# A change to a kernel

A Trainium2 kernel in Tile. Each change is traced through the code before it is run; then its result is given, and at the end why.

## The inputs

From the reference program:

~~~python
D_MODEL = 1024
BATCH = 1
SEQ = 1024
DEPTH = 1
DEC_BATCH = 1
DEC_SEQ = 32
PAST_LEN = 512
CHUNK = 64
N_HEADS = 16
HEAD_DIM = 64
ATTN_WIDTH = N_HEADS * HEAD_DIM
CONV_WIDTH = D_MODEL
CONV_K = 31
CONV_HIST = CONV_K - 1
Q_BLOCK = 128
EPS = 1e-6
OFF_Q = 0
OFF_K = OFF_Q + ATTN_WIDTH
OFF_V = OFF_K + ATTN_WIDTH
OFF_F = OFF_V + ATTN_WIDTH
OFF_GA = OFF_F + N_HEADS
OFF_UA = OFF_GA + ATTN_WIDTH
OFF_UB = OFF_UA + CONV_WIDTH
OFF_GB = OFF_UB + CONV_WIDTH
OFF_MA = OFF_GB + CONV_WIDTH
OFF_MB = OFF_MA + D_MODEL
IN_WIDTH = OFF_MB + D_MODEL
kernel_name = "fox_conformer_gated_hybrid_step"
_drawn_inputs = setup_inputs
def setup_inputs(seed: int = 0) -> dict:
    key = jax.random.key(seed)
    ks = jax.random.split(key, 20)
    nrm = lambda k, shape, scale: jax.random.normal(k, shape, jnp.float32) * scale
    return {
        "x_prompt": nrm(ks[0], (BATCH, SEQ, D_MODEL), 1.0),
        "x_sample": nrm(ks[1], (DEC_BATCH, DEC_SEQ, D_MODEL), 1.0),
        "cache_k": nrm(ks[2], (DEPTH, DEC_BATCH, PAST_LEN, N_HEADS, HEAD_DIM), 1.0),
        "cache_v": nrm(ks[3], (DEPTH, DEC_BATCH, PAST_LEN, N_HEADS, HEAD_DIM), 1.0),
        "cache_logf": jax.nn.log_sigmoid(nrm(ks[4], (DEPTH, DEC_BATCH, PAST_LEN, N_HEADS), 1.0) + 2.5),
        "state_conv": nrm(ks[5], (DEPTH, DEC_BATCH, CONV_HIST, CONV_WIDTH), 0.5),
        "norm_g": 1.0 + nrm(ks[6], (DEPTH, D_MODEL), 0.02),
        "w_in": nrm(ks[7], (DEPTH, D_MODEL, IN_WIDTH), D_MODEL ** -0.5),
        "b_f": jax.random.uniform(ks[8], (DEPTH, N_HEADS), jnp.float32, 1.0, 4.0),
        "q_g": 1.0 + nrm(ks[9], (DEPTH, HEAD_DIM), 0.02),
        "k_g": 1.0 + nrm(ks[10], (DEPTH, HEAD_DIM), 0.02),
        "w_dw": nrm(ks[11], (DEPTH, CONV_K, CONV_WIDTH), CONV_K ** -0.5),
        "b_dw": nrm(ks[12], (DEPTH, CONV_WIDTH), 0.02),
        "ln_g": 1.0 + nrm(ks[13], (DEPTH, CONV_WIDTH), 0.02),
        "ln_b": nrm(ks[14], (DEPTH, CONV_WIDTH), 0.02),
        "w_pa": nrm(ks[15], (DEPTH, ATTN_WIDTH, D_MODEL), ATTN_WIDTH ** -0.5),
        "w_pb": nrm(ks[16], (DEPTH, CONV_WIDTH, D_MODEL), CONV_WIDTH ** -0.5),
        "w_out": nrm(ks[17], (DEPTH, D_MODEL, D_MODEL), D_MODEL ** -0.5),
    }
def setup_inputs(seed=0):
    import zlib
    import numpy as np
    out = dict(_drawn_inputs(seed))
    spreads = {}
    factors = {'cache_logf': 6.42, 'q_g': 8.0, 'b_dw': 7.667, 'ln_g': 8.0, 'ln_b': 8.0}
    for name, (base, spread) in spreads.items():
        noise = np.random.default_rng([zlib.crc32(name.encode()), seed]).standard_normal(out[name].shape)
        drawn = base * np.exp(spread * noise) if base else spread * noise
        out[name] = __import__('jax').numpy.asarray(drawn.astype(out[name].dtype))
    for name, factor in factors.items():
        out[name] = (out[name] * factor).astype(out[name].dtype)
    return out
~~~

## The kernel

This version passes the check below. Parts that the changes do not touch are left out, as marked.

~~~python
from contextlib import ExitStack
import numpy as np
import concourse.bass as bass
import concourse.tile as tile
from concourse import mybir
F32 = mybir.dt.float32
F32R = mybir.dt.float32r
BF16 = mybir.dt.bfloat16
AF = mybir.ActivationFunctionType
ALU = mybir.AluOpType
AX = mybir.AxisListType
D = 1024
T = 1024
TS = 32
TT = T + TS
PAST = 512
H = 16
HD = 64
KT = 8
CH = 352
KC = 31
EPS = 1e-6
UW = 30 + T + 30 + TS
CW = T + 30 + TS
LNO = ((0,), (1, 2), (3,), (4, 5), (6,), (7,), ())
LNEXP = "natural_log_exp_and_others"
NFILL = 16
R_U, R_V, R_T, R_S, R_A = 0.3, 0.25, 0.26, 0.1, 0.3
HB = 264
HT = 2 * HB
SPILL = 4
NWARM = 46
SAT = (2, 6, 10, 14)
SKEYS = PAST + TS
VC = 260
GROUPS = ("ua", "ub", "ga", "ma", "k", "q", "gb", "mb")
OUTW = ("pb", "pa", "out")
WIDX = {(g, f): i * 8 + f for i, g in enumerate(GROUPS + OUTW) for f in range(8)}
V_NG, V_BDW, V_LNG, V_LNB, V_QG, V_KG, V_WDW, V_BF = 0, 8, 16, 24, 32, 33, 34, 282
NV = 298
# ... lines 41 to 44 left out
def build(tc, xT, xt, wv, wf, ckT, cv, clT, stT, vec, cst, yT, kT, vO, lfO, cpT, csT):
    nc = tc.nc
    es = ExitStack()
    PS = bass.MemoryType.PSUM
    def pool(name, bufs=1, stack=es, **kw):
        return stack.enter_context(tc.tile_pool(name=name, bufs=bufs, reuse_waits="tile", **kw))
    dram = es.enter_context(tc.tile_pool(name="scr", bufs=1, space=bass.MemoryType.DRAM))
# ... lines 52 to 54 left out
    s_vs = dram.tile([TS, D], F32, name="s_vs")
    s_aq = dram.tile([H, 4, T], F32, name="s_aq")
    s_ak = dram.tile([H, 4, T], F32, name="s_ak")
    s_cs = dram.tile([H, SKEYS], F32, name="s_cs")
    s_g = {g: dram.tile([8, 128, TT], F32, name=f"s_{g}") for g in ("ma", "mb", "ga", "gb")}
    s_ya = dram.tile([8, 128, TT], F32, name="s_ya")
    s_y = dram.tile([8, 128, TT], F32, name="s_y")
    s_o = dram.tile([8, 128, TT], F32, name="s_o")
    s_u = dram.tile([8, 128, UW], F32, name="s_u")
    s_x = dram.tile([2, 128, 4, HT], F32, name="s_x")
    cp = pool("cp")
    lnp = pool("lnp")
    mean = lnp.tile([128, TT], F32, name="mean")
    rstd = lnp.tile([128, TT], F32, name="rstd")
    rawp = []
    wps = []
    def f32(ap):
        return ap.bitcast(F32)
    def load_raw(key, offset=2000):
        with tc.high_priority(offset=offset):
            rawp.append(rawp.pop(0))
            raw = rawp[-1].tile([128, KT, 128], F32, name="raw", tag="raw", bufs=1)
            nc.sync.dma_start(raw, wf[WIDX[key]])
        return raw
    def split_w(raw, offset=2000):
        with tc.high_priority(offset=offset):
            wps.append(wps.pop(0))
# ... lines 82 to 97 left out
    chores = []
    pace = {"tick": 0, "n": 0, "rate": 0.0, "credit": 0.0}
    def later(n, fn):
        pace["n"] += 1
        late.append((pace["tick"] + n, pace["n"], fn))
        late.sort(key=lambda e: e[:2])
    def beat():
        pace["tick"] += 1
        while late and late[0][0] <= pace["tick"]:
            late.pop(0)[2]()
        if taps or chores:
            pace["credit"] += pace["rate"]
        while pace["credit"] >= 0 and (taps or chores):
            if chores:
                cost, fn = chores.pop(0)
                fn()
            else:
                cost = taps.pop(0)() or 1.0
            pace["credit"] -= cost
# ... lines 117 to 136 left out
    def proj(*a):
        for _ in steps(*a):
            pass
    xp = pool("xp")
    xh = xp.tile([128, KT, TT], F32R, name="xh", tag="h")
    xl = xp.tile([128, KT, TT], F32R, name="xl", tag="l")
    X = lambda kt, sl: xh[:, kt, sl]
    XL = lambda kt, sl: xl[:, kt, sl]
    pps = ExitStack()
    pq = pool("pq", 1, stack=pps, space=PS)
    pjA = pool("pjA", 4, stack=pps, space=PS)
    class Banks:
        n = 0
        def tile(self, *a, **k):
            self.n += 1
            return (pq if self.n % 5 == 4 else pjA).tile(*a, **k)
    pj = Banks()
    st = pool("st", 2, stack=pps, space=PS)
    tr = pool("tr", 1, stack=pps, space=PS)
    pcv = ExitStack()
    cvp = pool("cvp", 2, stack=pcv, side="right")
    pwp = ExitStack()
    wps.append(pool("wp", 2, stack=pwp, side="right"))
    rawp.append(wps[0])
# ... lines 161 to 163 left out
    def pump(n):
        for _ in range(min(n, len(taps))):
            taps.pop(0)()
    PCS = ((0, T, 0), (T + 30, TS, T))
    sides = {}
    def shift_of(y):
        shift = cvp.tile([128, TT], F32, name="shift", bufs=1)
        ones = vp.tile([128, 128], F32, name="ones", bufs=1)
# ... lines 172 to 179 left out
        sides["shift"] = shift
# ... lines 181 to 183 left out
    def from_shift(f, y):
        shift = sides["shift"]
        for o, n, a in PCS:
            nc.vector.tensor_sub(y[:, o:o + n], y[:, o:o + n], shift[:, a:a + n])
    def into_sums(f, y):
# ... lines 189 to 199 left out
        if f == 7:
            sides["ready"] = True
    def sums(f):
        return [lambda: from_shift(f, sides["y", f]), lambda: into_sums(f, sides["y", f])]
# ... lines 204 to 206 left out
    def conv_taps(f):
        def tap(i):
            u = us[f]
            w = vec_t[:, V_WDW + f * KC + i:V_WDW + f * KC + i + 1]
            if i == 0:
                y = sides["y", f] = cvp.tile([128, CW], F32, name="y", tag="y")
                nc.scalar.activation(y, u[:, 0:CW], AF.Identity, bias=vcol(V_BDW, f), scale=w)
                return 0.1
            y = sides["y", f]
            t = nc.vector.scalar_tensor_tensor(y, u[:, i:i + CW], w, y, op0=ALU.mult, op1=ALU.add)
            if "attention" in sides:
                tc.keep_in_program_order(t)
            if i == KC - 1:
                kept(f, y)
                sides["done", f] = True
# ... lines 222 to 230 left out
    def pieces(o, n):
        if o + n <= T:
            return ((slice(0, n), slice(30 + o, 30 + o + n)),)
        return ((slice(0, T - o), slice(30 + o, 30 + T)), (slice(T - o, n), slice(60 + T, 60 + T + TS)))
    def u_tile(f, u=None):
        if u is None:
            while f > 1 and ("done", f - 2) not in sides:
# ... lines 238 to 250 left out
    def u_steps(f, pj):
        u = u_tile(f)
        def ev_ub(c, sl, ps):
            for a, b in pieces(c * CH, CH):
                nc.scalar.copy(u[:, b], ps[:, a])
            if c == 2:
                for b in (slice(30, 30 + T), slice(60 + T, 60 + T + TS)):
                    sides["sigmoid"] = nc.scalar.activation(u[:, b], u[:, b], AF.Sigmoid)
# ... lines 259 to 261 left out
        for g, ev in (("ub", ev_ub), ("ua", ev_ua)):
            for _ in steps((g, f), X, XL, pj, ev):
                yield
        u_done(f)
    def u_proj(*a, **k):
        for _ in u_steps(*a, **k):
            pass
    xi = ExitStack()
    xip = pool("xip", 1, stack=xi, side="right")
    vec_t = cp.tile([128, NV], F32, name="vec_t")
    cst_t = xip.tile([128, NCST], F32, name="cst_t")
    xtok = {}
    def load_tok(t):
        r = min(128, TT - 128 * t)
        xtok[t] = xip.tile([128, D], F32, name="xtok", tag="xtok", bufs=9)
        nc.sync.dma_start(xtok[t][:r], xt[128 * t:128 * t + r, :])
    order = ExitStack()
    E = mybir.EngineType
    order.enter_context(tc.manual_schedule(engines={E.PE, E.DVE, E.Activation}))
    raws = [xip.tile([128, KT, 128], F32, name="raw0", tag="raw0", bufs=2) for _ in range(2)]
    with tc.high_priority(offset=9000):
# ... lines 283 to 285 left out
        nc.sync.dma_start(raws[0], wf[WIDX["ub", 0]])
        nc.sync.dma_start(vec_t, vec)
        nc.sync.dma_start(raws[1], wf[WIDX["ua", 0]])
# ... lines 289 to 293 left out
        warm = tr.tile([128, 512], F32, name="warm", tag="tr")
        for i in range(NWARM):
            nc.tensor.matmul(warm[:, :256], idle[:, :128], idle[:, :256], start=(i == 0), stop=(i == NWARM - 1))
    def vcol(base, f):
        return vec_t[:, base + f:base + f + 1]
    eps_t = cp.tile([128, 1], F32, name="eps_t")
    nc.vector.memset(eps_t, EPS)
    ident = cp.tile([128, 128], F32, name="ident")
    smask = cp.tile([128, TS], F32, name="smask")
    cmask = cp.tile([128, 128], F32, name="cmask")
    bones = cp.tile([128, 128], F32R, name="bones", tag="ob")
# ... lines 305 to 311 stand in the diff
    nc.scalar.preload_act_table_set(LNEXP)
    def newton(out, v, y):
        nc.vector.tensor_mul(out, y, y)
        nc.vector.scalar_tensor_tensor(out, out, -0.5, v, op0=ALU.mult, op1=ALU.mult)
        nc.vector.scalar_tensor_tensor(out, out, 1.5, y, op0=ALU.add, op1=ALU.mult)
    half = slice(0, D // 2), slice(D // 2, D)
    rows = lambda t: min(128, TT - 128 * t)
    def squares(t, act=True, sl=slice(0, D), acc=None):
        r = rows(t)
        acc = rs9[:r, t:t + 1] if acc is None else acc
        sq = xip.tile([128, D], F32, name="sq", tag="sq", bufs=2)[:r, sl]
# ... lines 323 to 325 left out
        else:
            nc.vector.scalar_tensor_tensor(sq, x, 1.0, x, op0=ALU.mult, op1=ALU.mult, accum_out=acc)
    def root(t0, nt):
        rs = rs9[:, t0:t0 + nt]
        v, y = [xip.tile([128, 4], F32, name=f"n4{i}", tag=f"n4{i}", bufs=2)[:, :nt] for i in range(2)]
        nc.vector.tensor_scalar(v, rs, 1.0 / D, EPS, op0=ALU.mult, op1=ALU.add)
        nc.scalar.activation(y, v, AF.Ln)
        nc.scalar.activation(y, y, AF.Exp, scale=-0.5)
        return lambda: newton(rs, v, y)
    def scale(t, h, pool=False):
        r = rows(t)
        x, f = xtok[t][:r, half[h]], rs9[:r, t:t + 1]
        if pool:
            nc.gpsimd.tensor_scalar(x, x, f, 1.0, op0=ALU.mult, op1=ALU.mult)
        else:
            nc.vector.tensor_scalar(x, x, f, None, op0=ALU.mult)
    behind = []
    def x_split(c, ws, u, jobs):
        o, n = XCH[c]
        sl = slice(o, o + n)
        pss = [pj.tile([128, 512], F32, name="pj", tag="pj") for _ in range(2)]
# ... lines 347 to 358 left out
        for kt in range(KT):
            pt = tr.tile([128, 512], F32, name="ptx", tag="tr") if kt % 3 == 2 else st.tile([128, 512], F32, name="ptx", tag="st")
            for j in range((n + 127) // 128):
                r = min(128, n - 128 * j)
                nc.tensor.transpose(pt[:, 128 * j:128 * j + r],
                                    xtok[o // 128 + j][:r, 128 * kt:128 * kt + 128], ident[:r, :r])
            nc.scalar.mul(xh[:, kt, sl], pt[:, :n], vcol(V_NG, kt))
            nc.vector.scalar_tensor_tensor(xl[:, kt, sl], pt[:, :n], vcol(V_NG, kt), f32(xh[:, kt, sl]),
                                           op0=ALU.mult, op1=ALU.subtract)
            for job in jobs.get(kt, ()):
                job()
            behind.append(lambda kt=kt: project(kt))
            if len(behind) > 2:
                behind.pop(0)()
    nc.vector.tensor_copy(ident, cst_t[:, C_ID:C_ID + 128])
    u0 = u_tile(0)
    ua0 = xip.tile([128, TT], F32, name="ua0")
    ws0 = [[xip.tile([128, KT, 128], F32R, name=a, tag=a, bufs=2) for a in ("wh0", "wl0")] for _ in range(2)]
# ... lines 377 to 379 left out
    def low(i, p, eng):
        ks = slice(*WSP[p])
        eng.tensor_sub(ws0[i][1][:, ks, :], raws[i][:, ks, :], f32(ws0[i][0][:, ks, :]))
    part = cp.tile([128, 1], F32, name="part")
    squares(0)
    squares(1, sl=half[0])
    squares(1, False, half[1], part)
    nc.vector.tensor_add(rs9[:, 1:2], rs9[:, 1:2], part)
    step = root(0, 2)
    high(0, 0)
    step()
    scale(0, 0)
    scale(1, 0, True)
    scale(1, 1, True)
    scale(0, 1)
    high(1, 0)
    low(0, 0, nc.vector)
    steps_of = {}
    def rooted(t0, nt):
        steps_of[t0] = root(t0, nt)
    def consts():
        nc.vector.tensor_copy(smask, cst_t[:, C_SM:C_SM + TS])
        nc.vector.tensor_copy(cmask, cst_t[:, C_CM:C_CM + 128])
        nc.vector.tensor_copy(bones, cst_t[:, C_BO:C_BO + 128])
        nc.vector.tensor_scalar(qg8, vec_t[:, V_QG:V_QG + 1], 0.125, None, op0=ALU.mult)
    plan.extend([("ub", 1), ("ua", 1)] + [("v", c) for c in range(4)] + [("ub", 2), ("ua", 2), ("ub", 3), ("ua", 3)])
    V, G = nc.vector, nc.gpsimd
    x_split(0, ws0, u0, {
        0: [lambda: low(1, 0, V), lambda: high(0, 1), lambda: low(0, 1, G)],
        1: [lambda: high(1, 1), lambda: low(1, 1, V), lambda: high(0, 2), lambda: low(0, 2, G)],
        2: [lambda: high(1, 2), lambda: low(1, 2, G), lambda: squares(2)],
        3: [lambda: squares(3), lambda: squares(4, False)],
        4: [lambda: rooted(2, 3)],
        5: [lambda: steps_of[2](), lambda: scale(2, 0), lambda: scale(3, 0, True), lambda: scale(4, 0)],
        6: [lambda: scale(3, 1, True), lambda: scale(2, 1)],
        7: [lambda: scale(4, 1)]})
    x_split(1, ws0, u0, {
# ... lines 417 to 420 left out
        4: [lambda: steps_of[5](), lambda: scale(5, 0), lambda: scale(6, 0, True)],
        5: [lambda: scale(7, 0), lambda: scale(8, 0), lambda: scale(6, 1, True)],
        6: [lambda: scale(5, 1), lambda: scale(7, 1)],
        7: [lambda: scale(8, 1)]})
# ... lines 425 to 427 left out
    xi.close()
    u_done(0)
    z = cp.tile([128, 9, H], F32, name="z")
    nc.vector.memset(z, 0.0)
    pvw = ExitStack()
    vp = pool("vp", 2, stack=pvw, side="right")
    xsm = vp.tile([128, KT, TS], F32, name="xsm", bufs=1)
    nc.vector.tensor_add(xsm, f32(xh[:, :, T:]), f32(xl[:, :, T:]))
    def split_v(c):
        wh2, wl2, raws2 = [], [], []
        for hf in range(2):
            with tc.high_priority(offset=1500):
                raw = vp.tile([128, 4, VC], F32, name="vraw", tag="vraw", bufs=2)
                nc.sync.dma_start(raw, wv[c, :, hf * 4:hf * 4 + 4, :])
                wh = vp.tile([128, 4, VC], F32R, name="vwh", tag="vwh", bufs=4)
                nc.scalar.copy(wh, raw)
                wl = vp.tile([128, 4, VC], F32R, name="vwl", tag="vwl", bufs=4)
                for k in (0, 2):
                    nc.gpsimd.tensor_sub(wl[:, k:k + 2, :], raw[:, k:k + 2, :], f32(wh[:, k:k + 2, :]))
            wh2.append(wh)
            wl2.append(wl)
            raws2.append(raw)
        def running():
# ... lines 451 to 455 left out
            pace["credit"] -= 1.3
            later(4, lambda: gathered(ps))
        def gathered(ps):
            v4 = vp.tile([TS, 4, VC], F32, name="v4", tag="v4", bufs=1)
            for j in range(4):
                nc.scalar.copy(v4[:, j, :], ps[32 * j:32 * j + 32, :VC])
            vs = vp.tile([TS, VC], F32, name="vs", tag="vs", bufs=1)
            nc.vector.tensor_reduce(vs, v4.rearrange("p j n -> p n j"), axis=AX.X, op=ALU.add)
            nc.vector.tensor_copy(z[:TS, 8, 4 * c:4 * c + 4], vs[:, 256:])
            nc.sync.dma_start(vO[T:, 256 * c:256 * c + 256], vs[:, :256])
            nc.sync.dma_start(s_vs[:, 256 * c:256 * c + 256], vs[:, :256])
        later(14, running)
        return wh2, wl2
    pace["rate"] = R_U
    u_proj(1, pj)
    for c in range(4):
        if c == 2:
            while ("done", 0) not in sides:
                pump(1)
            def shifted():
                shift_of(sides["y", 0])
                taps[:0] = sums(0)
            later(6, shifted)
        pace["rate"] = R_V
        wh2, wl2 = split.pop(("v", c))
        for t in range(8):
# ... lines 482 to 492 left out
            vf = vp.tile([128, 256], F32, name="vf", tag="vf", bufs=6)
            nc.scalar.copy(vf, ps[:, :256])
            nc.scalar.copy(z[:, t, 4 * c:4 * c + 4], ps[:, 256:260])
            nc.sync.dma_start(vO[t * 128:t * 128 + 128, 256 * c:256 * c + 256], vf)
            nc.sync.dma_start(s_v[t, :, 256 * c:256 * c + 256], vf)
    pvw.close()
# ... lines 499 to 507 stand in the diff
        nc.scalar.copy(dst[0][:, j, :], t)
        nc.vector.tensor_sub(dst[1][:, j, :], t, f32(dst[0][:, j, :]))
    def t_build(j):
        b11, b12, b22 = [tm.tile([128, HT], F32, name=a, tag=a) for a in ("b11", "b12", "b22")]
        t1 = t1f[:, j, :]
        def joined(b, k, s):
# ... lines 514 to 519 left out
        return [lambda: nc.vector.tensor_add(b11, f32(xh[:, j, LO]), f32(xl[:, j, LO])),
                lambda: nc.vector.tensor_sub(t1, b11, b12),
                lambda: (nc.vector.tensor_sub(b12, b12, b22), nc.scalar.copy(t3[0][:, j, :], b12)),
                lambda: (nc.vector.tensor_add(b22, b22, t1), nc.scalar.copy(t2[0][:, j, :], b22)),
                lows,
                lambda: nc.vector.tensor_sub(t2[1][:, j, :], b22, f32(t2[0][:, j, :])),
                lambda: (nc.vector.tensor_sub(b11, b11, b22), parts(t4, j, b11))]
# ... lines 527 to 538 stand in the diff
    W = {}
    S0 = [0]
    def at(t, fn):
        later(t - pace["tick"], fn)
    def raws_of(i):
        if i >= NP:
            return
        g, f, g2, f2 = pairs[i]
        with tc.high_priority(offset=2500):
            w = W[i] = {}
            for a, key in (("a", (g, f)), ("b", (g2, f2))):
                w[a] = pw.tile([128, KT, 128], F32, name="raw" + a, tag="raw" + a, bufs=2)
# ... lines 551 to 553 left out
    def w_sum(i, dst, x, y, own=None):
        w = W[i]
        if own:
            w[dst] = pw.tile([128, 4, 128], F32, name=own, tag=own)
# ... lines 558 to 560 left out
    def w_split(i, k):
        raw = W[i][PROD[k][0]]
        with tc.high_priority(offset=2000):
            wh = pw.tile([128, 4, 128], F32R, name="swh", tag="swh", bufs=4)
            nc.scalar.copy(wh, raw)
            wl = pw.tile([128, 4, 128], F32R, name="swl", tag="swl", bufs=4)
            nc.gpsimd.tensor_sub(wl, raw, f32(wh))
        W[i][k] = wh, wl
    def prepare(i):
        if i >= NP:
            return
        s = S0[0] + i * BP
        at(s - 30, lambda: w_sum(i, "s1", "a21", "a22", "s1"))
        at(s - 27, lambda: w_sum(i, "s2", "s1", "a11", "s2"))
        at(s - 24, lambda: w_sum(i, "s3", "a11", "a21"))
        at(s + 23, lambda: w_sum(i, "s4", "s2", "a12"))
        for k in range(7):
            at(s + 8 * k - LEAD, lambda k=k: w_split(i, k))
    PROD = (("a11", "b11", 0, True, True), ("s2", "t2", 1, True, True), ("s3", "t3", 2, True, True),
            ("s1", "t1", 3, True, True), ("a12", "b21", 0, False, True), ("a22", "t4", 2, False, True),
# ... lines 581 to 586 left out
    for n, t in (("t2", t2), ("t3", t3), ("t4", t4)):
        t_op(n, t)
    S0[0] = pace["tick"] + 12 * KT
    at(S0[0] - 60, lambda: (raws_of(0), raws_of(1)))
    for n, a in enumerate((xh, xl)):
        nc.sync.dma_start(s_x[n], f32(a[:, 0:4, HI]))
# ... lines 593 to 612 stand in the diff
        return ap.rearrange("p (c n) -> p c n", c=2)
    def tile_t():
        return ev.tile([128, HT], F32, name="t", tag="t", bufs=3)
    def mul_u(u, half, a, b):
        if half:
            nc.vector.tensor_mul(u[:, 30 + HT:30 + T], a[:, :T - HT], b[:, :T - HT])
            nc.vector.tensor_mul(u[:, 60 + T:60 + T + TS], a[:, T - HT:], b[:, T - HT:])
        else:
            nc.vector.tensor_mul(u[:, 30:30 + HT], a, b)
    class Gates:
        def __init__(self, s, g, f, g2, f2):
            self.rows = (g, f), (g2, f2)
            self.fn = AF.Silu if g == "ga" else None
        def block(self, r, half, put):
            t = tile_t()
            put(t)
            g, f = self.rows[r]
            def out():
                if self.fn is not None:
# ... lines 632 to 638 stand in the diff
                nc.scalar.copy(two(t), b)
            else:
                sides["set"] = "silu"
                nc.scalar.activation(two(t), b, self.fn)
            g, f = self.rows[0]
            nc.sync.dma_start(s_g[g][f, :, LO], t)
    class Inputs:
# ... lines 646 to 648 left out
        def block(self, r, half, put):
            if not half:
                self.u = u = u_tile(self.f, kqps[0].tile([128, UW], F32, name="u"))
                put(u[:, 30:30 + HT])
                nc.vector.tensor_mul(u[:, 30:30 + HT], u[:, 30:30 + HT], self.sig)
# ... lines 654 to 656 left out
            if r:
                self.ua = t
                return
            sides["set"] = "sigmoid"
            nc.scalar.activation(t, t, AF.Sigmoid)
            def end():
                mul_u(self.u, 1, self.ua, t)
                u_done(self.f, self.u)
            later(3, end)
        def c11(self, b):
            self.sig = tile_t()
            sides["set"] = "sigmoid"
            nc.scalar.activation(two(self.sig), b, AF.Sigmoid)
    class Keys:
# ... lines 671 to 673 left out
        def tile(self, r):
            if r not in self.n:
                self.n[r] = kqps[0].tile([128, TT], F32, name="qn", tag=f"qn{r}")
            return self.n[r]
        def block(self, r, half, put):
            sl = HI if half else LO
            put(self.tile(r)[:, sl])
            self.norm(r, half)
        def c11(self, b):
            nc.scalar.copy(two(self.tile(0)[:, LO]), b)
            self.norm(0, 0)
        def norm(self, r, half):
            f, qn = self.f, self.tile(r)
            gv, dst, smp = (qg8, s_q, qs_t) if r else (vec_t[:, V_KG:V_KG + 1], s_k, ks_t)
# ... lines 688 to 698 stand in the diff
                nc.vector.tensor_sub(s[0], s[2], f32(s[1]))
            def root():
                pm = bank()
                for c in range(2):
# ... lines 703 to 709 stand in the diff
                    sides["set"] = LNEXP
                    nc.scalar.preload_act_table_set(LNEXP)
                nc.scalar.activation(two(ri), pm[:, :, :HB], AF.Ln, bias=eps_t, scale=1.0 / HD)
                nc.scalar.activation(ri, ri, AF.Exp, scale=-0.5)
            def scaled():
                nc.vector.scalar_tensor_tensor(qn[:, sl], qn[:, sl], gv, s[2], op0=ALU.mult, op1=ALU.mult)
            def out():
                nc.scalar.copy(s[1][:, :n], qn[:, o:o + n])
                nc.gpsimd.tensor_sub(s[0][:, :n], qn[:, o:o + n], f32(s[1][:, :n]))
                nc.sync.dma_start(dst[0, f * 128:(f + 1) * 128, o:o + n], f32(s[1][:, :n]))
                nc.sync.dma_start(dst[1, f * 128:(f + 1) * 128, o:o + n], f32(s[0][:, :n]))
                if not r:
                    nc.sync.dma_start(kT[f, :, sl], qn[:, sl])
                if half:
                    nc.gpsimd.tensor_scalar(smp[:, f, :], qn[:, T:TT], 1.0, 1.0, op0=ALU.mult, op1=ALU.mult)
            for d, fn in ((0, square), (3, low), (15 if (r, half) == (1, 1) else 22, root), (22 if (r, half) == (1, 1) else 28, scaled), (32, out)):
                at(t0 + d, fn)
    KIND = {"k": Keys, "ub": Inputs}
    def products(i):
        s = S0[0] + i * BP
        assert pace["tick"] == s
        prepare(i + 1)
        at(s + 34, lambda: raws_of(i + 2))
        p = KIND.get(pairs[i][0], Gates)(s, *pairs[i])
        ps = {}
        kept = {}
        def p1_out():
            kept["v"] = ev.tile([128, HT], F32, name="v", tag="v")
            nc.scalar.copy(two(kept["v"]), ps[0])
        def n2_out():
            kept["n"] = ev.tile([128, HT], F32, name="n", tag="n")
# ... lines 741 to 749 left out
        for t, fn in ((9, p1_out), (18, n2_out), (26, v3_out), (34, lambda: p.block(1, 1, c22)),
                      (42, lambda: p.c11(ps[0])), (50, lambda: p.block(1, 0, c21)), (58, lambda: p.block(0, 1, c12))):
            at(s + t, fn)
        for k, (wn, xn, b, first, last) in enumerate(PROD):
            wh, wl = W[i].pop(k)
            oh, ol = OPS[xn]
            if first:
                ps[b] = bank("ABCD"[b])[:, :, :HB]
            for c in range(2):
                for kt in range(4):
                    for n, (a, x) in enumerate(((wh, oh), (wl, oh), (wh, ol))):
                        nc.tensor.matmul(ps[b][:, c, :], a[:, kt, :], x(kt, c), start=(first and kt == 0 and n == 0),
# ... lines 762 to 848 stand in the diff
        def load(self):
            h = self.h
            self.q = [hps[h % 2].tile([n, T], F32R, name=a, tag=a) for a, n in (("QA", 68), ("QB", 128), ("KA", 68),
                                                                                ("KB", 128))]
            QA, QB, KA, KB = self.q
            hs = slice(64 * h, 64 * h + 64)
# ... lines 855 to 859 left out
            nc.sync.dma_start(f32(QA[64:68]), s_aq[h])
            nc.sync.dma_start(f32(KA[0:64]), s_k[0, hs, :])
            nc.sync.dma_start(f32(KA[64:68]), s_ak[h])
            if h % 2 == 0 and hvp:
                self.load_v()
        def load_v(self):
            h = self.h
            self.V = heads[h + 1].V = hvp[0].tile([128, 8, 128], F32, name="V", tag="V")
            nc.sync.dma_start(self.V, s_v[:, :, 64 * h:64 * h + 128].rearrange("b t d -> t b d"))
    p2 = ExitStack()
    hps, hvp = [], []
    heads = [Head(h) for h in range(H)]
# ... lines 872 to 879 stand in the diff
        nc.sync.dma_start(raw, wf[WIDX["gb", 6]])
        hps.append(pool("hp0", 1, stack=p2, side="right"))
        heads[0].load()
        first["p"] = w0 = pool("w0", 1, stack=p2, side="right")
        first["w"] = wh, wl = [w0.tile([128, KT, 128], F32R, name=a, tag=a) for a in ("wh", "wl")]
        nc.scalar.copy(wh, raw)
        def low(k0, k1):
            nc.gpsimd.tensor_sub(wl[:, k0:k1, :], raw[:, k0:k1, :], f32(wh[:, k0:k1, :]))
        for n, (k0, k1) in enumerate(WSP):
            later(6 * n + 2, lambda k0=k0, k1=k1: low(k0, k1))
    def restore():
# ... lines 891 to 897 stand in the diff
    sides["attention"] = True
    while late:
        pace["tick"] += 1
        while late and late[0][0] <= pace["tick"]:
            late.pop(0)[2]()
    sides["tables"] = nc.scalar.preload_act_table_set(LNEXP)
    order.close()
    pst.close()
    es.enter_context(tc.manual_schedule(engines={E.PE}))
    pace["rate"], pace["credit"] = R_A, 0.0
    wpB = pool("wpB", 1)
    wps[:] = [wpB, first["p"]]
# ... lines 910 to 915 stand in the diff
    hps.append(pool("hp1", 1, stack=p2, side="right"))
    hvp.append(pool("hv", 2, stack=p2, side="right"))
    heads[0].load_v()
    ap = pool("ap", 2, stack=p2, side="right")
    def t352(name, bufs):
        return sg.tile([128, CH], F32, name=name, tag=name, bufs=bufs)
    def gate_steps(g, f, pj):
        def ev(c, sl, ps):
# ... lines 924 to 926 left out
        return steps((g, f), X, XL, pj, ev)
    fills = [("gb", f) for f in range(6, 8)] + [(g, f) for g in ("ma", "mb") for f in range(8)]
# ... lines 929 to 932 left out
    def fill(n):
        for _ in range(n):
            next(flow, None)
    class Sample:
        def __init__(self, g):
            self.g = g
        def load(self):
            g = self.g
            self.kc = kc = ap.tile([128, 2, PAST], F32, name="kc", tag="kc", bufs=1)
# ... lines 942 to 944 left out
            self.pf = pf = ap.tile([128, SKEYS], F32, name="pf", tag="pf", bufs=1)
            for j in range(4):
                nc.sync.dma_start(pf[32 * j:32 * j + 32, :], s_cs[4 * g + j:4 * g + j + 1, :].broadcast_to([32, SKEYS]))
        def scores(self):
            g, kc, pf = self.g, self.kc, self.pf
            ps = psS.tile([128, 2, 512], F32, name="psS", tag="S")
            for j in range(4):
# ... lines 952 to 954 left out
                nc.tensor.matmul(ps[32 * j:32 * j + 32, 1, :TS], q, ks_t[rows, 2 * g + j // 2, :],
                                 start=True, stop=True)
            nc.vector.scalar_tensor_tensor(pf[:, :PAST], ps[:, 0, :], cq[:, g:g + 1], pf[:, :PAST],
                                           op0=ALU.add, op1=ALU.subtract)
            nc.vector.scalar_tensor_tensor(pf[:, PAST:], ps[:, 1, :TS], cq[:, g:g + 1], pf[:, PAST:],
                                           op0=ALU.add, op1=ALU.subtract)
            nc.vector.tensor_add(pf[:, PAST:], pf[:, PAST:], smask)
            nm = ap.tile([128, 3], F32, name="nm", tag="nm", bufs=6)
            nc.vector.tensor_reduce(nm[:, 0:1], pf, axis=AX.X, op=ALU.max, negate=True)
            nc.scalar.activation(pf, pf, AF.Exp, bias=nm[:, 0:1], accum_out=nm[:, 1:2])
            nc.vector.reciprocal(nm[:, 2:3], nm[:, 1:2])
            nc.vector.tensor_scalar(pf, pf, nm[:, 2:3], None, op0=ALU.mult)
        def turn(self):
            pf = self.pf
            self.pts = pts = ap.tile([128, 7, 128], F32, name="pts", tag="kc", bufs=1)
            g = self.g
            self.vn = pts[:TS, 5:7, :].rearrange("p a n -> p (a n)")
            nc.sync.dma_start(pts[:TS, 5:7, :], s_vs[:, 256 * g:256 * g + 256].rearrange("p (a n) -> p a n", a=2))
            pt = psT.tile([128, 512], F32, name="ptr2", tag="T")
            for b in range(4):
                nc.tensor.transpose(pt[:, 128 * b:128 * b + 128], pf[:, 128 * b:128 * b + 128], ident)
            nc.scalar.copy(pts[:, 0:4, :], pt.rearrange("p (b q) -> p b q", b=4))
            pt = psT.tile([128, 512], F32, name="ptr2", tag="T")
            nc.tensor.transpose(pt[:TS, :128], pf[:, PAST:], ident)
            nc.scalar.copy(pts[:TS, 4, :], pt[:TS, :128])
        def values(self):
            vc, vn, pts, g = self.vc, self.vn, self.pts, self.g
            po = psT.tile([128, 512], F32, name="po", tag="T")
            for p in range(2):
                for b in range(5):
                    for j in (2 * p, 2 * p + 1):
                        o = po[64 * (j % 2):64 * (j % 2) + 64, 32 * p:32 * p + 32]
                        js, qs = slice(64 * j, 64 * j + 64), slice(32 * j, 32 * j + 32)
                        v, t = (vc[:, b, js], pts[:, b, qs]) if b < 4 else (vn[:, js], pts[:TS, 4, qs])
                        nc.tensor.matmul(o, v, t, start=(b == 0), stop=(b == 4))
            nc.vector.tensor_copy(os_t[:, 2 * g:2 * g + 2, :], po[:, :64].rearrange("p (a n) -> p a n", a=2))
    class Block:
        def __init__(self, head, i):
            self.head, self.i = head, i
        def scores(self):
# ... lines 995 to 1008 left out
            nm = ap.tile([128, 3], F32, name="nm", tag="nm", bufs=6)
            nc.vector.tensor_reduce(nm[:, 0:1], ps[:, :nb, :w], axis=AX.XY, op=ALU.max, negate=True)
            self.P = P = ap.tile([128, T], F32, name="P", tag="P", bufs=3)
            with tc.issue_after(sides["tables"].ins):
                nc.scalar.activation(P[:, :nk].rearrange("p (b w) -> p b w", b=nb), ps[:, :nb, :w], AF.Exp,
                                     bias=nm[:, 0:1], accum_out=nm[:, 1:2])
            nc.vector.reciprocal(nm[:, 2:3], nm[:, 1:2])
            nc.gpsimd.tensor_scalar(P[:, :nk], P[:, :nk], nm[:, 2:3], 1.0, op0=ALU.mult, op1=ALU.mult)
        def turn(self):
# ... lines 1018 to 1020 left out
            for u in range((i + 4) // 4):
                nj = min(4, i + 1 - 4 * u)
                pt = psT.tile([128, 512], F32, name="ptr2", tag="T")
                for j in range(nj):
                    nc.tensor.transpose(pt[:, 128 * j:128 * j + 128],
                                        P[:, 128 * (4 * u + j):128 * (4 * u + j) + 128], ident)
                put = nc.vector.tensor_copy if u else nc.scalar.copy
                put(pt_[:, 4 * u:4 * u + nj, qo], pt[:, :128 * nj].rearrange("p (j q) -> p j q", j=nj))
        def values(self):
            c, e = self.i // 4, self.head.h % 2
            V, ot, p = self.head.V, self.head.ot, PT[self.i // 4]
# ... lines 1032 to 1034 left out
            for j in range(0, njb, 2):
                q0 = 256 if j == njb - 2 else 0
                for o in range(2):
                    nc.tensor.matmul(po[64 * o:64 * o + 64, q0:], V[:, j + o, hd], p[:, j + o, q0:],
# ... lines 1039 to 1044 left out
            if e == 1:
                if c == 0:
                    self.head.g = ap.tile([128, T], F32, name="ga", tag="kc", bufs=1)
                    nc.sync.dma_start(self.head.g, s_g["ga"][self.head.h // 2, :, :T])
# ... lines 1049 to 1051 left out
    PT = [ap.tile([128, 4 * n, 512], F32, name=f"pt{n}", bufs=1) for n in (1, 2)]
    for n, pt_ in enumerate(PT):
# ... lines 1054 to 1060 left out
    def start(b):
        if getattr(b, "i", 1) == 0:
            h = b.head
            if h.h % 2 == 0:
                h.ot = heads[h.h + 1].ot = ap.tile([128, T], F32, name="ot", tag="ot", bufs=2)
# ... lines 1066 to 1074 left out
    def layernorm():
        shift = sides["shift"]
        for _ in range(4):
            yield
        yield from over_channels(mean, lambda sl, ps: nc.scalar.mul(mean[:, sl], ps, 1.0 / D))
        def put(sl, ps):
            t = t352("t", 3)
            nc.scalar.activation(t, mean[:, sl], AF.Square)
            nc.vector.scalar_tensor_tensor(rstd[:, sl], ps, 1.0 / D, t, op0=ALU.mult, op1=ALU.subtract)
            nc.vector.tensor_add(mean[:, sl], mean[:, sl], shift[:, sl])
            nc.vector.tensor_scalar(rstd[:, sl], rstd[:, sl], EPS, None, op0=ALU.add)
        yield from over_channels(rstd, put)
        for c in range(6):
# ... lines 1088 to 1090 left out
            nc.scalar.activation(y, y, AF.Exp, scale=-0.5)
# ... lines 1092 to 1096 left out
    ones_f = cp.tile([128, 128], F32, name="ones_f", tag="ob")
# ... lines 1098 to 1104 left out
    for n, b in enumerate(seq):
# ... lines 1106 to 1119 left out
        if "ready" in sides:
# ... lines 1121 to 1124 left out
    for _ in flow:
        pass
    assert not taps and not late and "ready" in sides
    p2.close()
    pcv.close()
    p3 = ExitStack()
    pj3 = pjC = pool("pj3", 8, stack=p3, space=PS)
    pap = pool("pap", 1, stack=p3, side="right")
    ah = pap.tile([128, KT, TT], F32R, name="ah", tag="h")
# ... lines 1134 to 1150 left out
    def ln_out(f):
# ... lines 1152 to 1159 left out
        if not chl:
            chl.append(xp.tile([128, KT, TT], F32R, name="c_h", tag="h"))
            chl.append(xp.tile([128, KT, TT], F32R, name="c_l", tag="l"))
# ... lines 1163 to 1165 left out
        for _ in gate_steps(*fills.pop(0), pj3):
# ... lines 1167 to 1174 left out
    def outproj(g, rh, rl, mk, between=lambda f: None):
# ... lines 1176 to 1180 left out
        ev = mk(0)
# ... lines 1182 to 1187 left out
    def mk_pa(f):
# ... lines 1189 to 1192 left out
        def ev(c, sl, ps):
# ... lines 1194 to 1200 left out
    def mk_pb(f):
        smb = big("smb")
        nc.sync.dma_start(smb, s_g["mb"][f])
        nc.scalar.activation(smb, smb, AF.Tanh, scale=0.5)
        ya = big("ya")
        nc.sync.dma_start(ya, s_ya[f])
        def ev(c, sl, ps):
# ... lines 1208 to 1213 left out
    def mk_out(f):
        xres = big("xres")
        nc.sync.dma_start(xres, xT[:, f, :])
        def ev(c, sl, ps):
# ... lines 1218 to 1227 left out
def layouts(x_prompt, x_sample, cache_k, cache_v, cache_logf, state_conv, norm_g, w_in, b_f, q_g, k_g,
# ... lines 1229 to 1246 left out
    clT = c(a["cache_logf"][0, 0].T)
# ... lines 1248 to 1265 left out
def unlayout(o):
# ... lines 1267 to 1270 left out
    lf = np.asarray(o["lfO"]).reshape(128, 9, H).transpose(1, 0, 2).reshape(9 * 128, H)
    cp = np.asarray(o["cpT"]).reshape(D, 30).T
# ... lines 1273 to 1291 left out
~~~

## The check

Each version is built for the chip and then run in the instruction-level simulator with its race detector on. The run must end, and the outputs must be finite and agree with the reference within bounds. A version can fail by a data race, a semaphore race, a deadlock, NaN or inf, wrong values, a read of memory that it has not written, or a refusal by the build. The simulator fills memory that was never written with NaN and refuses most reads of bytes that still belong to an earlier tile. Tile gives a tile its slot at its first write; tiles of one tag take their slots in the order in which the code first writes them, while other ready work may be reordered; a deadlock over slots is found when the kernel is built.

## Change 1, to the kernel above

~~~diff
--- before.py
+++ after.py
@@ -305,7 +305,6 @@
     qg8 = cp.tile([128, 1], F32, name="qg8")
     qs_t = cp.tile([128, 8, TS], F32, name="qs_t")
     ks_t = cp.tile([128, 8, TS], F32, name="ks_t")
-    os_t = cp.tile([128, 8, TS], F32, name="os_t")
     rs9 = cp.tile([128, 9], F32, name="rs9")
     cq = cp.tile([128, 4], F32, name="cq")
     nc.vector.memset(rs9, 1.0)
@@ -499,9 +498,92 @@
     pst = ExitStack()
     pt = pool("pt", 1, stack=pst)
     pw = pool("pw", 1, stack=pst)
+    ev = pool("ev", 1, stack=pst)
+    pfp = ExitStack()
+    fps = [pool("fp", 1, stack=pfp)]
     ptm = ExitStack()
     tm = pool("tm", 1, stack=ptm, side="right")
     t2, t3, t4 = [[pt.tile([128, 4, HT], F32R, name=n + a) for a in "hl"] for n in ("t2", "t3", "t4")]
+    NZ = 9 * H
+    zf = z.rearrange("p a b -> p (a b)")
+    def small(name):
+        return fps[0].tile([128, NZ], F32, name=name, tag=name)
+    def log_sigmoid():
+        lf = fps[0].tile([128, 9, H], F32, name="lf")
+        lff = lf.rearrange("p a b -> p (a b)")
+        az, ee, s2, ac = small("az"), small("ee"), small("s2"), small("ac")
+        V = nc.vector
+        ops = [
+            lambda: V.tensor_add(z, z, vec_t[:, V_BF:V_BF + H].unsqueeze(1).broadcast_to([128, 9, H])),
+            lambda: (V.scalar_tensor_tensor(az, zf, -1.0, zf, op0=ALU.mult, op1=ALU.max),
+                     nc.scalar.activation(ee, az, AF.Exp, scale=-1.0)),
+            lambda: V.tensor_scalar(ac, ee, 2.0, None, op0=ALU.add),
+            lambda: V.reciprocal(ac, ac),
+            lambda: V.tensor_mul(ee, ee, ac),
+            lambda: V.tensor_mul(s2, ee, ee),
+            lambda: V.tensor_scalar(ac, s2, 1.0 / 17, None, op0=ALU.mult),
+        ]
+        for m in range(7, 0, -1):
+            ops.append(lambda m=m: V.scalar_tensor_tensor(ac, ac, 1.0 / (2 * m + 1), s2, op0=ALU.add, op1=ALU.mult))
+        ops += [
+            lambda: V.scalar_tensor_tensor(ac, ac, 1.0, ee, op0=ALU.add, op1=ALU.mult),
+            lambda: V.tensor_scalar(az, zf, 0.0, None, op0=ALU.min),
+            lambda: (V.scalar_tensor_tensor(lff, ac, -2.0, az, op0=ALU.mult, op1=ALU.add),
+                     nc.sync.dma_start(lfO, lff)),
+        ]
+        sides["lf"] = lf
+        for n, op in enumerate(ops):
+            later(2 * n, op)
+        later(2 * len(ops) + 6, forget_sums)
+    def forget_sums():
+        lf = sides["lf"]
+        lfT = fps[0].tile([H, TT], F32, name="lfT")
+        def turned(c):
+            pt = tr.tile([128, 512], F32, name="ptr", tag="tr")
+            for t in range(4 * c, min(4 * c + 4, 9)):
+                r = 128 if t < 8 else TS
+                nc.tensor.transpose(pt[:H, (t % 4) * 128:(t % 4) * 128 + r], lf[:r, t, :], ident[:r, :r])
+            w = min(512, TT - c * 512)
+            nc.vector.tensor_copy(lfT[:, c * 512:c * 512 + w], pt[:H, :w])
+            if c == 2:
+                forget_rows(lfT)
+        for c in range(3):
+            later(6 * c, lambda c=c: turned(c))
+    def forget_rows(lfT):
+        fp = fps[0]
+        on16 = fp.tile([H, T], F32R, name="on16")
+        nc.gpsimd.memset(f32(on16), 1.0)
+        mn = fp.tile([H, 128], F32, name="mn")
+        nc.gpsimd.memset(mn, -1.0)
+        ls = fp.tile([H, SKEYS], F32, name="ls")
+        nc.sync.dma_start(ls[:, :PAST], clT)
+        ch, cl = [fp.tile([H, T], F32R, name=n) for n in ("ch", "cl")]
+        cc = lfT[:, :T]
+        V = nc.vector
+        ops = [
+            (0.1, lambda: V.tensor_copy(ls[:, PAST:], lfT[:, T:])),
+            (1.4, lambda: V.tensor_tensor_scan(cc, f32(on16), cc, 0.0, op0=ALU.mult, op1=ALU.add)),
+            (0.8, lambda: (V.tensor_tensor_scan(ls, f32(on16)[:, :SKEYS], ls, 0.0, op0=ALU.mult, op1=ALU.add),
+                           nc.sync.dma_start(s_cs, ls))),
+            (0.8, lambda: V.tensor_copy(ch, cc)),
+            (0.8, lambda: V.tensor_sub(cl, cc, f32(ch))),
+        ]
+        def out():
+            for i in range(2):
+                nc.sync.dma_start(s_aq[:, i, :].rearrange("h (a n) -> h a n", n=128),
+                                  mn.unsqueeze(1).broadcast_to([H, 8, 128]))
+                nc.sync.dma_start(s_ak[:, 2 + i, :], f32(on16))
+            for i, rw in enumerate((ch, cl)):
+                nc.sync.dma_start(s_aq[:, 2 + i, :], f32(rw))
+                nc.sync.dma_start(s_ak[:, i, :], f32(rw))
+            for h in range(H):
+                nc.sync.dma_start(cq[32 * (h % 4):32 * (h % 4) + 32, h // 4:h // 4 + 1],
+                                  s_cs[h, PAST:].rearrange("(n o) -> n o", o=1))
+        for n, (_, op) in enumerate(ops + [(0, out)]):
+            later(4 * n + 2, op)
+    def to_keys():
+        pfp.close()
+        kqps.append(pool("kqp", 1, stack=pkq, side="right"))
     t1f = tm.tile([128, 4, HT], F32, name="t1f")
     LO, HI = slice(0, HT), slice(HT, TT)
     def parts(dst, j, t):
@@ -527,12 +609,12 @@
     def t_next(j):
         if j < 4:
             chores[:0] = [(0.6, fn) for fn in t_build(j)] + [(0.0, lambda: t_next(j + 1))]
-    others = [("ub", 5, "ua", 5), ("ub", 6, "ua", 6), ("ub", 7, "ua", 7), ("ga", 0, "ga", 1),
-              ("ga", 2, "ga", 3), ("ga", 4, "ga", 5), ("ga", 6, "ga", 7), ("gb", 2, "gb", 3)]
-    pairs = [("gb", 0, "gb", 1), ("ub", 4, "ua", 4)]
+    others = [("ub", 4, "ua", 4), ("ub", 5, "ua", 5), ("ub", 6, "ua", 6), ("ub", 7, "ua", 7), ("ga", 0, "ga", 1),
+              ("ga", 2, "ga", 3), ("ga", 4, "ga", 5), ("ga", 6, "ga", 7)]
+    pairs = [("gb", 0, "gb", 1)]
     for i in range(8):
         pairs += [("k", i, "q", i), others[i]]
-    pairs += [("gb", 4, "gb", 5)]
+    pairs += [("gb", 2, "gb", 3), ("gb", 4, "gb", 5)]
     NP = len(pairs)
     BP = 56
     LEAD = 22
@@ -593,20 +675,19 @@
     prepare(0)
     t_next(0)
     pace["rate"] = R_T
+    later(10, log_sigmoid)
     for f in (2, 3):
         u_proj(f, pj)
-    assert pace["tick"] == S0[0] and not chores
+    assert pace["tick"] == S0[0] and not chores, (len(chores), pace["tick"] - S0[0])
     t1 = (xh[:, 0:4, HI], xl[:, 0:4, HI])
     for j in range(4):
         parts(t1, j, t1f[:, j, :])
     ptm.close()
     pwp.close()
     pps.close()
-    ev = pool("ev", 1, stack=pst)
     psW = pool("psW", 1, stack=pst, space=PS)
-    pfp = ExitStack()
     pkq = ExitStack()
-    fps, kqps = [], []
+    kqps = []
     def bank(tag="B"):
         return psW.tile([128, 2, 512], F32, name="ps" + tag, tag=tag)
     def two(ap):
@@ -632,7 +713,7 @@
                     sides["set"] = "silu"
                     nc.scalar.activation(t, t, self.fn)
                 nc.sync.dma_start(s_g[g][f, :, HI if half else LO], t)
-            later(6 if r and half else 2, out)
+            later(8 if r and half else 2, out)
         def c11(self, b):
             t = tile_t()
             if self.fn is None:
@@ -688,11 +769,11 @@
             sl = HI if half else LO
             o = sl.start
             n = T - HT if half else HT
-            t0 = self.s + {(1, 1): 36, (0, 0): 62, (1, 0): 72, (0, 1): 112}[r, half]
+            t0 = self.s + {(1, 1): 36, (0, 0): 62, (1, 0): 70, (0, 1): 116}[r, half]
             s = []
             def square():
                 s.extend(kqps[0].tile([128, HT], F32R, name=a, tag=a, bufs=2) for a in ("sa", "sb"))
-                s.append(kqps[0].tile([128, HT], F32, name="sf", tag="sf", bufs=1))
+                s.append(kqps[0].tile([128, HT], F32, name="sf", tag="sf", bufs=2))
                 nc.scalar.activation(s[2], qn[:, sl], AF.Square)
                 nc.scalar.copy(s[1], s[2])
             def low():
@@ -703,7 +784,7 @@
                     cs = slice(c * HB, c * HB + HB)
                     nc.tensor.matmul(pm[:, c, :HB], bones, s[1][:, cs], start=True, stop=False)
                     nc.tensor.matmul(pm[:, c, :HB], bones, s[0][:, cs], start=False, stop=True)
-                s[2] = ri = kqps[0].tile([128, HT], F32, name="sf", tag="sf", bufs=1)
+                s[2] = ri = kqps[0].tile([128, HT], F32, name="sf", tag="sf", bufs=2)
                 later(3, lambda: powers(pm, ri))
             def powers(pm, ri):
                 if sides.get("set") != LNEXP:
@@ -762,87 +843,7 @@
                                          stop=(kt == 3 and n == 2), skip_group_check=not first)
                     beat()
         del W[i]
-    NZ = 9 * H
     zf = z.rearrange("p a b -> p (a b)")
-    def small(name):
-        return fps[0].tile([128, NZ], F32, name=name, tag=name)
-    def log_sigmoid():
-        fps.append(pool("fp", 1, stack=pfp, side="right"))
-        lf = fps[0].tile([128, 9, H], F32, name="lf")
-        lff = lf.rearrange("p a b -> p (a b)")
-        az, ee, s2, ac = small("az"), small("ee"), small("s2"), small("ac")
-        V = nc.vector
-        ops = [
-            lambda: V.tensor_add(z, z, vec_t[:, V_BF:V_BF + H].unsqueeze(1).broadcast_to([128, 9, H])),
-            lambda: (V.scalar_tensor_tensor(az, zf, -1.0, zf, op0=ALU.mult, op1=ALU.max),
-                     nc.scalar.activation(ee, az, AF.Exp, scale=-1.0)),
-            lambda: V.tensor_scalar(ac, ee, 2.0, None, op0=ALU.add),
-            lambda: V.reciprocal(ac, ac),
-            lambda: V.tensor_mul(ee, ee, ac),
-            lambda: V.tensor_mul(s2, ee, ee),
-            lambda: V.tensor_scalar(ac, s2, 1.0 / 17, None, op0=ALU.mult),
-        ]
-        for m in range(7, 0, -1):
-            ops.append(lambda m=m: V.scalar_tensor_tensor(ac, ac, 1.0 / (2 * m + 1), s2, op0=ALU.add, op1=ALU.mult))
-        ops += [
-            lambda: V.scalar_tensor_tensor(ac, ac, 1.0, ee, op0=ALU.add, op1=ALU.mult),
-            lambda: V.tensor_scalar(az, zf, 0.0, None, op0=ALU.min),
-            lambda: (V.scalar_tensor_tensor(lff, ac, -2.0, az, op0=ALU.mult, op1=ALU.add),
-                     nc.sync.dma_start(lfO, lff)),
-        ]
-        sides["lf"] = lf
-        for n, op in enumerate(ops):
-            later(2 * n, op)
-        later(2 * len(ops) + 14, forget_sums)
-    def forget_sums():
-        lf = sides["lf"]
-        lfT = fps[0].tile([H, TT], F32, name="lfT")
-        def turned(c):
-            pt = bank()[:, 0, :]
-            for t in range(4 * c, min(4 * c + 4, 9)):
-                r = 128 if t < 8 else TS
-                nc.tensor.transpose(pt[:H, (t % 4) * 128:(t % 4) * 128 + r], lf[:r, t, :], ident[:r, :r])
-            w = min(512, TT - c * 512)
-            nc.vector.tensor_copy(lfT[:, c * 512:c * 512 + w], pt[:H, :w])
-            if c == 2:
-                forget_rows(lfT)
-        for c in range(3):
-            later(5 * c, lambda c=c: turned(c))
-    def forget_rows(lfT):
-        fp = fps[0]
-        on16 = fp.tile([H, T], F32R, name="on16")
-        nc.gpsimd.memset(f32(on16), 1.0)
-        mn = fp.tile([H, 128], F32, name="mn")
-        nc.gpsimd.memset(mn, -1.0)
-        ls = fp.tile([H, SKEYS], F32, name="ls")
-        nc.sync.dma_start(ls[:, :PAST], clT)
-        ch, cl = [fp.tile([H, T], F32R, name=n) for n in ("ch", "cl")]
-        cc = lfT[:, :T]
-        V = nc.vector
-        ops = [
-            (0.1, lambda: V.tensor_copy(ls[:, PAST:], lfT[:, T:])),
-            (1.4, lambda: V.tensor_tensor_scan(cc, f32(on16), cc, 0.0, op0=ALU.mult, op1=ALU.add)),
-            (0.8, lambda: (V.tensor_tensor_scan(ls, f32(on16)[:, :SKEYS], ls, 0.0, op0=ALU.mult, op1=ALU.add),
-                           nc.sync.dma_start(s_cs, ls))),
-            (0.8, lambda: V.tensor_copy(ch, cc)),
-            (0.8, lambda: V.tensor_sub(cl, cc, f32(ch))),
-        ]
-        def out():
-            for i in range(2):
-                nc.sync.dma_start(s_aq[:, i, :].rearrange("h (a n) -> h a n", n=128),
-                                  mn.unsqueeze(1).broadcast_to([H, 8, 128]))
-                nc.sync.dma_start(s_ak[:, 2 + i, :], f32(on16))
-            for i, rw in enumerate((ch, cl)):
-                nc.sync.dma_start(s_aq[:, 2 + i, :], f32(rw))
-                nc.sync.dma_start(s_ak[:, i, :], f32(rw))
-            for h in range(H):
-                nc.sync.dma_start(cq[32 * (h % 4):32 * (h % 4) + 32, h // 4:h // 4 + 1],
-                                  s_cs[h, PAST:].rearrange("(n o) -> n o", o=1))
-        for n, (_, op) in enumerate(ops + [(0, out)]):
-            later(3 * n + 2, op)
-    def to_keys():
-        pfp.close()
-        kqps.append(pool("kqp", 1, stack=pkq, side="right"))
     class Head:
         def __init__(self, h):
             self.h = h
@@ -872,8 +873,7 @@
     first = {}
     s = S0[0]
     pace["rate"] = R_S
-    at(s + 2, log_sigmoid)
-    at(s + BP + 48, to_keys)
+    at(s + BP + 30, to_keys)
     def to_heads():
         pkq.close()
         raw = pw.tile([128, KT, 128], F32, name="rawa", tag="rawa", bufs=2)
@@ -891,7 +891,7 @@
         for n, a in enumerate((xh, xl)):
             nc.sync.dma_start(f32(a[:, 0:4, HI]), s_x[n])
     e = s + NP * BP
-    at(e - 21, to_heads)
+    at(e - 62, to_heads)
     at(e - 19, restore)
     for i in range(NP):
         products(i)
@@ -910,6 +910,7 @@
     rawp[:] = [wpB]
     split["gb", 6] = first["w"]
     sg = pool("sg")
+    os_t = sg.tile([128, 8, TS], F32, name="os_t", bufs=1)
     psS = pool("psS", 2, stack=p2, space=PS)
     pq = pool("pq", 1, stack=p2, space=PS)
     psT = pool("psT", 3, stack=p2, space=PS)
~~~

### Trace

1. The hunks, in order:
   - `os_t` leaves `cp`.
   - `ev` and `fp` (`fps`, `pfp`) open on the left after `pw`, before `tm`. `log_sigmoid`, `forget_sums`, `forget_rows` and `to_keys` move up. Transposes take `tr` tag "tr" instead of `bank()`. Steps become 6 and 4 ticks apart.
   - `others` and `pairs` are reordered.
   - `later(10, log_sigmoid)` is added and the assert gains a message. The later `ev` and `pfp` lines go.
   - The gate output delay goes from 6 to 8.
   - Offset (1,0) goes 72 to 70 and (0,1) goes 112 to 116. Tag `sf` gets 2 slots.
   - The old functions are removed. `to_keys` moves to s+BP+30 and `to_heads` to e-62.
   - `os_t` is made in `sg`.

2. `os_t`: `sg = pool("sg")` opens on `es`, and the tile is made before `Sample.values` is traced, which writes `os_t[:, 2 * g:2 * g + 2, :]`. For g = 0..3 that covers all 8 rows. The name is bound in `build` before the call.

3. Is the PSUM pool `tr` still open when the transposes are traced? The two `u_proj` calls give 2 x 2 groups x 3 chunks x 8 kt = 96 beats, matching `12 * KT`. Counting from zero, `log_sigmoid` fires at 10. `ops` has 7 + 7 + 3 = 17 entries, so they run at 10, 12, ..., 42. `forget_sums` fires at 10 + 34 + 6 = 50, and `turned` at 50, 56 and 62. `forget_rows` then sets ops at 64, 68, 72, 76 and 80, and `out` at 84. `pps.close()` comes after 96, so `tr` is open. A [128,512] fp32 tile is one 2 KiB bank. `lfT` widths are 512, 512 and 32, total 1056.

4. Who writes `z` before its new first reader? Rows t=0..7 come from `nc.scalar.copy(z[:, t, ...])` in the v loop, traced before `pvw.close()`. Row 8 comes from `gathered`, which takes tiles from `vp`, closed by that same line. Both precede tick 10 in trace order. Its padding rows are zeroed by `nc.vector.memset(z, 0.0)`. `vec_t` and `ident` were filled earlier. Values arrive in time.

5. Operands of the moved block: the VectorE copies in `turned` read PSUM `pt` with one PSUM input and write SBUF; GpSimd memsets only `on16` and `mn` in SBUF. Legal. The second `zf` binding is a repeat of the first. `split` and the chore list are untouched, and the moved ops use `later`, not `chores`, so the assert's chore count keeps its old value.

6. Pool nesting: the left side gets `pt`, `pw`, `ev`, `fp`; the right side has `cvp`, `wp`, `tm`. `tm`, then `wp` close on the right. `pfp.close()` removes the top of the left. `kqp` goes on the right over `cvp`. The order of closing is LIFO on each side.

7. Space is now the question, because `fp` and `ev` coexist with `tm` and `wp`, which they did not before. Left side, bytes per partition:
   - `cp`, printed tiles, padded to 32: 1216 + 32 + 512 + 128 + 512 + 512 + 32 + 1024 + 1024 + 64 + 32 + 32 + 576 = 5696.
   - `lnp`: 2 x 4224 = 8448.
   - `xp`: 2 x 8 x 1056 x 4 = 67584.
   - `pt`: six tiles of 4 x 528 x 4 = 8448, total 50688.
   - `pw`: rawa, rawb 2 x 2 x 4096 = 16384; s1, s2 4096; swh, swl 2 x 4 x 2048 = 16384; total 36864.
   - `ev`: t 3 x 2112, v and n 2112 each, at least 10560.
   - `fp`: lf, az, ee, s2, ac 5 x 576 = 2880; lfT 4224; on16 4096; mn 512; ls 2176; ch, cl 8192; total 22080.
   - Sum: 201920.

8. Right side:
   - `cvp`: shift 4224, y 2 x 4352 = 8704, `u` tiles of 1116 x 4 = 4464, padded 4480. The line making `u` is left out; one slot gives 4480, two give 8960.
   - `wp`: raw 4096, plus wh and wl, whose line is left out. One slot each gives 8192; the pool's default of 2 gives 16384.
   - `tm`: b11, b12, b22 6336 and t1f 8448, total 14784.
   - Low sum 44480, likely sum 57152.

9. Totals at `later(10, ...)` through tick 96: at least 201920 + 44480 = 246400, likely 259072. The Trainium skill's page on SBUF gives 224 KiB active per partition, 229376 bytes, of which about 208 KiB is usable after the descriptor scratch. The lower total exceeds even the physical size by 17024 bytes.

10. Does the count agree with the passing code? There, this phase lacks `ev` and `fp` and has `os_t`: 259072 - 32640 + 1024 = 227456, just under 229376. The Keys phase then had 180864 left, 21888 `cvp`, and `kqp` of 8448 + 4480 + 8448 + 2112 = 23488, total 226240. Both are under 224 KiB though above 208 KiB, so in this build the scratch is evidently not fully withheld. The bound taken is therefore the physical one, and the new total still breaks it.

11. Could late first writes rescue it, `ev` being unused before S0? Dropping `ev` entirely leaves 235840 on the low counts and 248512 on the likely ones. Both remain above 229376. Nor are the others idle: `t2`..`t4` are being filled, `raws_of` loads at tick 36, `wp` serves `u_proj`, and `tm` is read at 96 by `parts(t1, j, t1f[:, j, :])`.

12. Remaining places. Keys phase with `sf` at 2 slots: 226240 + 2112 - 1024 = 227328, fits. Pair list: 1 + 16 + 2 = 19, as 2 + 16 + 1 = 19 before; gb 0..5 are all still covered. `to_keys` at s+86 precedes the first `Keys.block` at s + 56 + 34 = s+90. The second pair being `k` uses `kqps[0]` only from there. `to_heads` at e-62 closes `kqp`: the last k pair starts at e - 4 x 56 = e-224 and its last op is 116 + 32 = 148 later, e-76. The last `Inputs` pair is index 8, long done. These hold.

13. Forecast: names, timing and values trace through, but the moved `fp` and `ev` pools stand beside `tm`, `wp` and `cvp`, needing at least 246400 bytes per partition of 229376. Placement should fail when the kernel is built, before any run. What remains open is how the builder sizes pools and the unseen `u` and `wh` lines, though low counts were taken for both.

Verdict before the run: the build refuses it (chance of passing: 13 in 100).

### Result

The version was refused by the build.

~~~text
ValueError: Not enough space for pool "fp" with 21.5625 kb per partition, max_allocated=0 in MemoryType.SB. There was 5.84375 kb per partition left
  Pool allocated at kernel.py:50
  line 1290, in kernel: build(tc, **aps)
  line 1224, in build: es.close()
~~~

## Why change 1 failed

Another version passed the same check. Against the failing version (the hunks that bear on the fault; 6 others are left out):

~~~diff
--- before.py
+++ after.py
@@ -498,20 +498,16 @@
     pst = ExitStack()
     pt = pool("pt", 1, stack=pst)
     pw = pool("pw", 1, stack=pst)
-    ev = pool("ev", 1, stack=pst)
-    pfp = ExitStack()
-    fps = [pool("fp", 1, stack=pfp)]
     ptm = ExitStack()
     tm = pool("tm", 1, stack=ptm, side="right")
     t2, t3, t4 = [[pt.tile([128, 4, HT], F32R, name=n + a) for a in "hl"] for n in ("t2", "t3", "t4")]
     NZ = 9 * H
     zf = z.rearrange("p a b -> p (a b)")
-    def small(name):
-        return fps[0].tile([128, NZ], F32, name=name, tag=name)
     def log_sigmoid():
-        lf = fps[0].tile([128, 9, H], F32, name="lf")
+        lf = cp.tile([128, 9, H], F32, name="lf")
+        box = [pw.tile([128, 4, 128], F32, name=a, tag=a).rearrange("p a b -> p (a b)") for a in ("s1", "s2")]
         lff = lf.rearrange("p a b -> p (a b)")
-        az, ee, s2, ac = small("az"), small("ee"), small("s2"), small("ac")
+        az, ee, s2, ac = [box[i // 2][:, NZ * (i % 2):NZ * (i % 2) + NZ] for i in range(4)]
         V = nc.vector
         ops = [
             lambda: V.tensor_add(z, z, vec_t[:, V_BF:V_BF + H].unsqueeze(1).broadcast_to([128, 9, H])),
@@ -533,13 +529,13 @@
         ]
         sides["lf"] = lf
         for n, op in enumerate(ops):
-            later(2 * n, op)
-        later(2 * len(ops) + 6, forget_sums)
+            later(3 * n, op)
     def forget_sums():
         lf = sides["lf"]
+        fps.append(pool("fp", 1, stack=pfp, side="right"))
         lfT = fps[0].tile([H, TT], F32, name="lfT")
         def turned(c):
-            pt = tr.tile([128, 512], F32, name="ptr", tag="tr")
+            pt = bank()[:, 0, :]
             for t in range(4 * c, min(4 * c + 4, 9)):
                 r = 128 if t < 8 else TS
                 nc.tensor.transpose(pt[:H, (t % 4) * 128:(t % 4) * 128 + r], lf[:r, t, :], ident[:r, :r])
@@ -685,9 +681,11 @@
     ptm.close()
     pwp.close()
     pps.close()
+    ev = pool("ev", 1, stack=pst)
     psW = pool("psW", 1, stack=pst, space=PS)
+    pfp = ExitStack()
     pkq = ExitStack()
-    kqps = []
+    fps, kqps = [], []
     def bank(tag="B"):
         return psW.tile([128, 2, 512], F32, name="ps" + tag, tag=tag)
     def two(ap):
@@ -873,6 +871,7 @@
     first = {}
     s = S0[0]
     pace["rate"] = R_S
+    at(s + 20, forget_sums)
     at(s + BP + 30, to_keys)
     def to_heads():
         pkq.close()
~~~

The builder had no room for pool `fp`. The cause is these lines, moved to just after `pw` opens:

`ev = pool("ev", 1, stack=pst)`
`fps = [pool("fp", 1, stack=pfp)]`

`log_sigmoid` and `forget_sums` now run during the last two `u_proj` calls. Both pools therefore stand beside `wp` and `tm`.

`fp` holds 5 x 576 + 4224 + 4096 + 512 + 2176 + 2 x 4096 = 22080 bytes, exactly the message's 21.5625 kb. The message leaves 5.84375 kb, or 5984 bytes, so 16096 are missing. `ev`, opened just before `fp`, takes at least 10560 bytes of its own; giving back 10560 would leave 16544, still too little for `fp`. In the kernel before the change both opened after `ptm.close()`, `pwp.close()` and `pps.close()`, which protected them.

The repair reopens `ev` after those closes. `forget_sums` opens `fp` on the right at `at(s + 20, forget_sums)`. The early `log_sigmoid` needs no pool of its own: `lf` goes to `cp` (576 bytes), and the four scratch arrays are 576-byte slices of the existing `pw` tags `s1` and `s2`. `fp` shrinks to 19200 bytes. This cures the overlap. The rule, that live pools must fit a partition, is the message's. Which neighbours the builder had counted at that point is likely but not printed.

On a chip. The build refuses this version, so no program exists and nothing reaches a chip.

The trace in hindsight. Steps 7 to 9 decided it. The 22080 bytes of `fp` match the message to the byte, and the sums 201920, 44480, 57152 and 246400 recount. The message's shortfall is 16096 bytes and it names `fp` alone, so it does not confirm the 17024 of step 9, a low total over all pools. If the bound is 229376 and every listed pool was counted, the message gives a total of 245472, which is 928 bytes under the "at least 246400" of steps 9 and 13, so that floor, the bound or the set of pools counted is slightly off. Step 8 rested on left-out lines for `u`, `wh` and `wl`. Step 10 inferred the bound from the passing kernel; even its low count there, 214784 bytes, is above 208 KiB (212992), which supports that inference. The result settles whether the builder rejects the overlap. The values of steps 3 to 6 and 12 were not run in this version.

To carry over. When a change opens a pool earlier or moves its work into an earlier phase, add its bytes per partition to every pool still open there, on both sides, including those that formerly closed first.
